# A change to a kernel

A Trainium2 kernel in raw Bass for eight cores. Each change is traced through the code before it is run; then its result is given, and at the end why.

## The inputs

From the reference program:

~~~python
D_MODEL = 1024
BATCH = 8
SEQ = 2048
DEPTH = 1
HG_HEADS = 4
HG_KEY_DIM = 128
HG_VAL_DIM = 128
HG_KEY_WIDTH = HG_HEADS * HG_KEY_DIM
HG_VAL_WIDTH = HG_HEADS * HG_VAL_DIM
HG_CHUNK = 64
ATT_GROUPS = ((128, 1), (512, 4), (2048, 16))
N_ATT_GROUPS = 3
ATT_HEADS = 8
ATT_HEAD_DIM = 64
ATT_WIDTH = ATT_HEADS * ATT_HEAD_DIM
ATT_BLOCK = 128
ALIBI_MAX = 8.0
D_FF = 2816
IN_SIZES = (HG_KEY_WIDTH, HG_KEY_WIDTH, HG_VAL_WIDTH, HG_VAL_WIDTH, N_ATT_GROUPS * 3 * ATT_WIDTH, D_MODEL, D_MODEL)
IN_COLS = sum(IN_SIZES)
EPS = 1e-6
NEG_INF = -1e30
kernel_name = "hybrid_hgrn2_dilated_alibi_macaron"
def setup_inputs(seed: int = 0) -> dict:
    key = jax.random.key(seed)
    ks = jax.random.split(key, 16)
    def nrm(k, shape, scale):
        return jax.random.normal(k, shape, jnp.float32) * scale
    return {
        "x": nrm(ks[0], (BATCH, SEQ, D_MODEL), 1.0),
        "ffn1_norm": 1.0 + nrm(ks[1], (DEPTH, D_MODEL), 0.02),
        "ffn1_w_gate_up": nrm(ks[2], (DEPTH, D_MODEL, 2 * D_FF), D_MODEL ** -0.5),
        "ffn1_w_down": nrm(ks[3], (DEPTH, D_FF, D_MODEL), D_FF ** -0.5),
        "mix_norm": 1.0 + nrm(ks[4], (DEPTH, D_MODEL), 0.02),
        "w_in": nrm(ks[5], (DEPTH, D_MODEL, IN_COLS), D_MODEL ** -0.5),
        "hg_lower_bounds": nrm(ks[6], (DEPTH + 1, HG_KEY_WIDTH), 0.1),
        "hg_out_norm": 1.0 + nrm(ks[7], (DEPTH, HG_VAL_WIDTH), 0.02),
        "w_branch_hg": nrm(ks[8], (DEPTH, HG_VAL_WIDTH, D_MODEL), HG_VAL_WIDTH ** -0.5),
        "w_branch_att": nrm(ks[9], (DEPTH, ATT_WIDTH, D_MODEL), ATT_WIDTH ** -0.5),
        "w_out": nrm(ks[10], (DEPTH, D_MODEL, D_MODEL), D_MODEL ** -0.5),
        "ffn2_norm": 1.0 + nrm(ks[11], (DEPTH, D_MODEL), 0.02),
        "ffn2_w_gate_up": nrm(ks[12], (DEPTH, D_MODEL, 2 * D_FF), D_MODEL ** -0.5),
        "ffn2_w_down": nrm(ks[13], (DEPTH, D_FF, D_MODEL), D_FF ** -0.5),
        "final_norm": 1.0 + nrm(ks[14], (D_MODEL,), 0.02),
    }
~~~

## The kernel

This version passes the check below. Parts that the changes do not touch are left out, as marked.

~~~python
import bisect
from contextlib import ExitStack
import numpy as np
import concourse.bass as bass
import concourse.mybir as mybir
from concourse.bass_utils import run_bass_kernel_spmd
F32 = mybir.dt.float32
BF16 = mybir.dt.bfloat16
AF = mybir.ActivationFunctionType
ALU = mybir.AluOpType
S = 2048
D = 1024
DFF = 2816
NJ = DFF // 128
EPS = 1e-6
NCORES = 8
ATT_GROUPS = ((128, 1), (512, 4), (2048, 16))
NEG = -30000.0
FFN_GROUPS = ((0, 1, 2, 3, 4, 5, 6), (7, 8, 9, 10, 11, 12, 13), (14, 15, 16, 17, 18, 19, 20, 21))
GMAX = 8
SEM_NS = 80.0
PE_TAIL_NS = 190.0
DMA_NS = 2000.0
DMA_BYTES_PER_NS = 300.0
class Tok:
    __slots__ = ("w", "r", "tw", "tr")
    def __init__(self):
        self.w = None
        self.r = {}
        self.tw = 0.0
        self.tr = 0.0
def toks(*shape):
    if len(shape) == 1:
        return [Tok() for _ in range(shape[0])]
    return [toks(*shape[1:]) for _ in range(shape[0])]
def flat(ts):
    out = []
    for t in ts:
        if isinstance(t, (list, tuple)):
            out.extend(flat(t))
        else:
            out.append(t)
    return out
class DSem:
    def __init__(self, h):
        self.h = h
        self.count = 0
class Stream:
    def __init__(self, name, gen, bias):
        self.name = name
        self.gen = gen
        self.bias = bias
        self.chunk = None
        self.gate = None
        self.done = False
class Prog:
    ENG = ("pe", "act", "dve", "pool", "sp")
    def __init__(self, nc, stack):
# ... lines 59 to 64 left out
        self.esem = {e: stack.enter_context(nc.semaphore("es_" + e)) for e in self.ENG}
        self.nds = 0
        self.chunk = []
        self.events = set()
        self.clk = {e: 0.0 for e in self.ENG}
        self.clk["dma"] = 0.0
    def dsem(self):
        self.nds += 1
        return DSem(self.stack.enter_context(self.nc.semaphore("ds%d" % self.nds)))
    def op(self, eng, fn, reads, writes, ns):
        self.chunk.append(("c", eng, [(fn, flat(reads), flat(writes))], ns, None))
    def dma(self, q, items, ds, nbytes):
        self.chunk.append(("d", q, [(fn, flat(r), flat(w)) for fn, r, w in items], nbytes, ds))
    def ready(self, o):
        kind, eng, items = o[0], o[1], o[2]
        t = 0.0
        for fn, reads, writes in items:
            for k in reads:
                if k.w is not None and not (eng == "pe" and k.w[0] == "E" and k.w[1] == "pe"):
                    t = max(t, k.tw)
            for k in writes:
                if k.w is not None and not (eng == "pe" and k.w[0] == "E" and k.w[1] == "pe"):
                    t = max(t, k.tw)
                t = max(t, k.tr)
        return t
    def start_of(self, chunk):
        t = self.clk[chunk[0][1]]
        for o in chunk:
            t = max(t, self.ready(o))
        return t
# ... lines 95 to 145 left out
    def wait_all(self, eng, evs):
        self.ops[eng].append(dict(waits=list(evs), fn=None, kind="w"))
# ... lines 148 to 183 left out
    def _resolve(self, ev):
        ns = self.need_sorted[ev[1]]
        return self.evval[ev[1]][ns[bisect.bisect_left(ns, ev[2])]]
# ... lines 187 to 216 left out
            def _(h):
                run("pe", h)
            @block.scalar
            def _(h):
                run("act", h)
            @block.vector
            def _(h):
                run("dve", h)
            @block.gpsimd
            def _(h):
                run("pool", h)
            @block.sync
            def _(h):
                run("sp", h)
def build_program():
    nc = bass.Bass("TRN2", target_bir_lowering=False)
    def dram(name, shape, kind="ExternalInput"):
        return nc.dram_tensor(name, list(shape), F32, kind=kind).ap()
# ... lines 235 to 246 left out
    with ExitStack() as st:
        P = Prog(nc, st)
        def sbuf(name, shape, dt):
            return st.enter_context(nc.sbuf_tensor("s_" + name, list(shape), dt))
        vecs = sbuf("vecs", [128, 48], F32)
        cstb = sbuf("cstb", [128, 640], BF16)
        ones_bf = sbuf("ones_bf", [128, 128], BF16)
# ... lines 254 to 256 left out
        sq = [sbuf("sq%d" % i, [128, 512], BF16) for i in range(2)]
        lnv = sbuf("lnv", [128, 512], F32)
        banks = [st.enter_context(nc.psum_tensor("bank%d" % i, [128, 512], F32)) for i in range(8)]
        base = -(-nc.sbuf_base // 64) * 64
        H0, X0 = base, base + 65536 + 32768
        placed = []
        def place(name, shape, dt, off, *ts):
            size = int(np.prod(shape[1:])) * (4 if dt == F32 else 2)
            assert off + size <= nc.sbuf_top, (name, off + size - nc.sbuf_top)
            h = nc.alloc_sbuf_tensor_at("s_" + name, list(shape), dt, offset=off)
            mine = flat(ts)
            for lo, hi, old in placed:
                if lo < off + size and off < hi:
                    for t in mine:
                        for o in old:
                            for key, ev in list(o.r.items()) + ([] if o.w is None else [(o.w[1] if o.w[0] == "E" else ("D", id(o.w[1])), o.w)]):
                                if key not in t.r or t.r[key][2] < ev[2]:
                                    t.r[key] = ev
                            t.tr = max(t.tr, o.tw, o.tr)
            placed.append((off, off + size, mine))
            return h
        def mm_ns(n):
            return max(n, 64) / 2.4 + 3.0
        def act_ns(n):
            return (200.0 + n) / 1.2
        def MM(out, lhsT, rhs, start, stop, reads, writes, n=512, skip=False):
            P.op("pe", lambda h: h.matmul(out, lhsT=lhsT, rhs=rhs, start=start, stop=stop, skip_group_check=skip), reads, writes, mm_ns(n))
        def TR(out, in_, ident_, reads, writes):
            P.op("pe", lambda h: h.transpose(out, in_, ident_), reads, writes, mm_ns(128))
        def ACT(out, in_, func, reads, writes, n=512, **kw):
            P.op("act", lambda h: h.activation(out=out, in_=in_, func=func, **kw), reads, writes, act_ns(n))
        def TT(eng, out, in0, in1, op, reads, writes, ns=690.0):
            P.op(eng, lambda h: h.tensor_tensor(out=out, in0=in0, in1=in1, op=op), reads, writes, ns)
        def STT(out, in0, scalar, in1, op0, op1, reads, writes, ns=720.0):
            P.op("dve", lambda h: h.scalar_tensor_tensor(out=out, in0=in0, scalar=scalar, in1=in1, op0=op0, op1=op1), reads, writes, ns)
        def TS(eng, out, in0, s1, s2, op0, op1, reads, writes, ns):
            P.op(eng, lambda h: h.tensor_scalar(out=out, in0=in0, scalar1=s1, scalar2=s2, op0=op0, op1=op1), reads, writes, ns)
        def CP(eng, out, in_, reads, writes, ns=690.0):
            P.op(eng, lambda h: h.tensor_copy(out=out, in_=in_), reads, writes, ns)
        def MS(eng, ap, val, writes, ns=300.0):
            P.op(eng, lambda h: h.memset(ap, val), (), writes, ns)
        def _dfn(out, in_):
            return lambda h: h.dma_start(out=out, in_=in_)
        def DMAG(q, items, ds, nbytes):
            P.dma(q, [(_dfn(o, i), r, w) for (o, i, r, w) in items], ds, nbytes)
        def DMA(q, out, in_, ds, nbytes, reads=(), writes=()):
            DMAG(q, [(out, in_, reads, writes)], ds, nbytes)
        hT_t = toks(8, 4)
        xn_t = toks(8, 4)
        vecs_t, cst_t, ones_t, oml_t, lbd_t, lnoml_t, lnv_t, rstd_t = toks(8)
        sq_t = toks(2)
        bt = toks(8)
# ... lines 309 to 317 left out
        def tsl(tt):
            return slice(tt * 512, (tt + 1) * 512)
        def setup():
            DMA("sp", vecs[:], vecs_d, P.dsem(), 24576, writes=[vecs_t])
            MS("dve", ones_bf[:], 1.0, [ones_t])
            TT("dve", lbd[:], vecs[:, 40:44], vecs[:, 36:40], ALU.subtract, [vecs_t], [lbd_t], 150.0)
            ACT(oml[:], lbd[:], AF.Sigmoid, [lbd_t], [oml_t], 4)
            ACT(lnoml[:], oml[:], AF.Ln, [oml_t], [lnoml_t], 4)
# ... lines 326 to 342 left out
        def norm_stream(tag, gcol, inplace, after):
            for tt in range(4):
                for c in range(8):
                    yield "h%s_%d_%d" % (tag, c, tt)
                    h_ = box["hT"]
                    ACT(sq[c % 2][:], h_[:, tt, c, :], AF.Square, [hT_t[c][tt]], [sq_t[c % 2]])
                    yield None
                    MM(banks[7][:], ones_bf[:], sq[c % 2][:], c == 0, c == 7, [sq_t[c % 2], ones_t], [bt[7]])
                    yield None
                ACT(lnv[:], banks[7][:], AF.Ln, [bt[7]], [lnv_t], scale=1.0 / D, bias=EPS)
                yield None
                ACT(banks[6][:], lnv[:], AF.Exp, [lnv_t], [bt[6]], scale=-0.5)
                yield None
                for c in range(8):
                    o_, ot = (h_[:, tt, c, :], hT_t[c][tt]) if inplace else (xnT[:, c, tsl(tt)], xn_t[c][tt])
                    STT(o_, h_[:, tt, c, :], vecs[:, gcol + c:gcol + c + 1], banks[6][:], ALU.mult, ALU.mult,
                        [hT_t[c][tt], bt[6], vecs_t], [ot], 745.0)
                    yield None
# ... lines 361 to 368 left out
        def spill(tt):
            DMA("sp", hsp_d[tt], box["hT"][:, tt, :, :].rearrange("p c t -> p (c t)"), P.dsem(), 2097152,
                reads=[hT_t[c][tt] for c in range(8)], writes=[hsp_t[tt]])
        out_ds = [P.dsem() for _ in range(8)]
        def store(tt, q):
            DMA("sp", outT_d[tt, :, q * 2048:(q + 1) * 2048], box["hT"][:, tt, q * 4:(q + 1) * 4, :].rearrange("p c t -> p (c t)"),
                out_ds[tt * 2 + q], 1048576, reads=[hT_t[c][tt] for c in range(q * 4, (q + 1) * 4)])
        ffn_box = {}
        def ffn_pre(which):
            wgu_t = toks(3)
            wgu_sb = [place("wgu%d_%d" % (which, i), [128, 2048], BF16, X0 + i * 4096, wgu_t[i]) for i in range(3)]
            ds_wgu = [P.dsem() for _ in range(3)]
            def load_wgu(j):
                DMA("pool", wgu_sb[j % 3][:], wgu_d[which][j], ds_wgu[j % 3], 1048576, writes=[wgu_t[j % 3]])
            ffn_box[which] = {"load": load_wgu, "sb": wgu_sb, "t": wgu_t}
            return ffn_box[which]
        def ffn_stream(which, xtag, htag):
            wd = wd_d[which]
            act_t, wd_t, sg_t = toks(GMAX, 4), toks(GMAX), toks(2)
            if which == 1:
                pre = ffn_pre(1)
                for j in range(3):
                    pre["load"](j)
                    yield None
            else:
                yield "pre0"
            load_wgu, wgu_sb, wgu_t = ffn_box[which]["load"], ffn_box[which]["sb"], ffn_box[which]["t"]
            sg = [place("sg%d_%d" % (which, i), [128, 512], F32, X0 + 12288 + i * 2048, sg_t[i]) for i in range(2)]
            ds_wd = P.dsem()
            cnt = {"b": 0, "d": 0}
            def gate_up(j, jj, tt):
                w = wgu_sb[j % 3]
                ts = tsl(tt)
                s_ = cnt["b"] % 2
                gb, ub = s_, 2 + s_
                cnt["b"] += 1
                for kc in range(8):
                    MM(banks[gb][:], w[:, kc * 128:(kc + 1) * 128], xnT[:, kc, ts], kc == 0, kc == 7,
                       [wgu_t[j % 3], xn_t[kc][tt]], [bt[gb]])
                yield None
                for kc in range(8):
                    MM(banks[ub][:], w[:, (8 + kc) * 128:(9 + kc) * 128], xnT[:, kc, ts], kc == 0, kc == 7,
                       [wgu_t[j % 3], xn_t[kc][tt]], [bt[ub]])
                yield None
                ACT(sg[s_][:], banks[gb][:], AF.Silu, [bt[gb]], [sg_t[s_]])
                yield None
                TT("dve", actT[:, jj, ts], sg[s_][:], banks[ub][:], ALU.mult, [sg_t[s_], bt[ub]], [act_t[jj][tt]])
                yield None
            def down(grp, m, tt):
                n = len(grp)
                db = 4 + cnt["d"] % 2
                cnt["d"] += 1
                for jj in range(n):
                    MM(banks[db][:], wd_sb[:, jj, m * 128:(m + 1) * 128], actT[:, jj, tsl(tt)], jj == 0, jj == n - 1,
                       [wd_t[jj], act_t[jj][tt]], [bt[db]])
                yield None
                h_ = box["hT"]
                STT(h_[:, tt, m, :], banks[db][:], 0.5, h_[:, tt, m, :], ALU.mult, ALU.add,
                    [bt[db], hT_t[m][tt]], [hT_t[m][tt]], 690.0)
                yield None
            if which == 1:
                yield "w_free"
            actT = place("actT%d" % which, [128, GMAX, S], BF16, X0 + 32768, act_t)
            for tt in range(4):
                yield "xn%s_%d" % (xtag, tt)
                for j in range(3):
                    yield from gate_up(j, j, tt)
            if which == 1:
                yield "w_done"
            wd_sb = place("wd%d" % which, [128, GMAX, 1024], BF16, X0 + 16384, wd_t)
            for gi, grp in enumerate(FFN_GROUPS):
                for jj, j in enumerate(grp):
# ... lines 441 to 450 left out
                if gi < 2:
# ... lines 452 to 454 left out
                    P.events.add("dn%d_%d" % (which, gi))
                else:
                    P.events.add("gu%d_done" % which)
                    for tt in range(4):
# ... lines 459 to 461 left out
            P.events.add("ffn%d_done" % which)
        ring = {}
        def hg_load():
            yield "dn0_1"
            whg_t = toks(8)
            whg_sb = place("whg", [128, 8, 2048], BF16, X0 + 65536, whg_t)
            ring["whg"] = (whg_sb, whg_t)
            for i in (0, 1, 2, 3, 4, 5, 6, 7):
                DMA("pool", whg_sb[:, i, :], whg_d[i], P.dsem(), 1048576, writes=[whg_t[i]])
                yield None
        def hg_proj():
            yield "gu0_done"
            T_t = toks(4)
            rmask_t, = toks(1)
            qg_t, kg_t, sog_t, dcs_t = toks(2), toks(2), toks(2), toks(2)
            v_t = toks(2, 4)
            T = [place("T%d" % i, [128, 512], F32, X0 + i * 2048, T_t[i]) for i in range(4)]
            qg = [place("qg%d" % i, [128, 512], BF16, X0 + 8192 + i * 1024, qg_t[i]) for i in range(2)]
            kg = [place("kg%d" % i, [128, 512], BF16, X0 + 10240 + i * 1024, kg_t[i]) for i in range(2)]
            sog = [place("sog%d" % i, [128, 512], BF16, X0 + 12288 + i * 1024, sog_t[i]) for i in range(2)]
            rmask = place("rmask", [128, 512], BF16, X0 + 14336, rmask_t)
            dcs = [place("dcs%d" % i, [128, 8], F32, X0 + 15360 + i * 32, dcs_t[i]) for i in range(2)]
            vt = [place("v%d" % i, [128, 4, 512], BF16, X0 + 98304 + i * 4096, v_t[i]) for i in range(2)]
            ring["hg"] = (qg, kg, sog, dcs, vt, qg_t, kg_t, sog_t, dcs_t, v_t)
            whg_sb, whg_t = ring["whg"]
            T1, T2, T3, T4 = T
            T1_t, T2_t, T3_t, T4_t = T_t
            MS("dve", rmask[:], 1.0, [rmask_t])
            MS("dve", rmask[:, 0:512:64], 0.0, [rmask_t])
            yield None
            B = 0
            def wcol(s_, kc, hh):
                col = kc * 512 + hh * 128
                return whg_sb[:, 2 * s_ + col // 2048, col % 2048:col % 2048 + 128], whg_t[2 * s_ + col // 2048]
            def proj(s_, hh, tt):
                for half in range(2):
                    for kc in range(half * 4, half * 4 + 4):
                        w, wt = wcol(s_, kc, hh)
                        MM(banks[B][:], w, xnT[:, kc, tsl(tt)], kc == 0, kc == 7, [wt, xn_t[kc][tt]], [bt[B]])
                    yield None
            for tt in range(4):
# ... lines 503 to 505 left out
                for i in range(4):
                    t0 = tt * 512 + i * 128
                    for half in range(2):
                        for kc in range(half * 4, half * 4 + 4):
                            wi = 4 + kc // 4
                            MM(banks[B][:], xnT[:, kc, t0:t0 + 128], whg_sb[:, wi, (kc % 4) * 512:(kc % 4 + 1) * 512], kc == 0, kc == 7,
                               [whg_t[wi], xn_t[kc][tt]], [bt[B]])
                        yield None
                    if P.clk["act"] < P.clk["dve"]:
                        ACT(vt[tt % 2][:, i, :], banks[B][:], AF.Copy, [bt[B]], [v_t[tt % 2][i]])
                    else:
                        CP("dve", vt[tt % 2][:, i, :], banks[B][:], [bt[B]], [v_t[tt % 2][i]])
                    yield None
                for hh in range(4):
                    u = tt * 4 + hh
                    b = u % 2
                    if u >= 2:
                        yield "hb_%d" % (u - 2)
                    yield from proj(1, hh, tt)
                    ACT(T1[:], banks[B][:], AF.Exp, [bt[B]], [T1_t])
                    yield None
                    ACT(T1[:], T1[:], AF.Ln, [T1_t], [T1_t], bias=1.0)
                    yield None
                    ACT(T2[:], T1[:], AF.Exp, [T1_t, lnoml_t], [T2_t], scale=-1.0, bias=lnoml[:, hh:hh + 1])
                    yield None
                    ACT(T3[:], T2[:], AF.Ln, [T2_t], [T3_t], scale=-1.0, bias=1.0)
                    yield None
                    yield from proj(0, hh, tt)
                    P.op("dve", lambda h: h.tensor_tensor_scan(out=T4[:], data0=rmask[:], data1=T3[:], initial=0.0,
                                                               op0=ALU.mult, op1=ALU.add), [rmask_t, T3_t], [T4_t], 1230.0)
                    yield None
                    ACT(T3[:], T4[:], AF.Exp, [T4_t], [T3_t])
                    yield None
                    ACT(T1[:], T4[:], AF.Exp, [T4_t], [T1_t], scale=-1.0)
                    yield None
                    TT("dve", qg[b][:], banks[B][:], T3[:], ALU.mult, [bt[B], T3_t], [qg_t[b]])
                    yield None
                    CP("dve", dcs[b][:], T3[:, 63:512:64], [T3_t], [dcs_t[b]], 200.0)
                    yield None
                    TT("pool", kg[b][:], T2[:], T1[:], ALU.mult, [T2_t, T1_t], [kg_t[b]], 1270.0)
                    yield None
                    P.events.add("hp_%d" % u)
                    yield from proj(3, hh, tt)
                    ACT(T4[:], banks[B][:], AF.Exp, [bt[B]], [T4_t], scale=-1.0)
                    yield None
                    ACT(T4[:], T4[:], AF.Ln, [T4_t], [T4_t], bias=1.0)
                    yield None
                    ACT(T4[:], T4[:], AF.Exp, [T4_t], [T4_t], scale=-1.0)
                    yield None
                    TT("dve", sog[b][:], T4[:], banks[B][:], ALU.mult, [T4_t, bt[B]], [sog_t[b]])
                    yield None
                    P.events.add("hq_%d" % u)
            P.events.add("hproj_done")
        def hg_state():
            yield "ffn0_done"
            yield "hp_0"
            kgk_t, scm_t, lnS_t = toks(3)
            lnS = place("lnS", [128, 512], F32, X0 + 22528, lnS_t)
            S_t = toks(4, 2)
            Sb_t = toks(2, 7)
            Sl_t = toks(4, 2)
            kgk = place("kgk", [128, 512], BF16, X0 + 24576, kgk_t)
            scm = place("scm", [128, 512], BF16, X0 + 25600, scm_t)
            S32 = [place("S32_%d" % i, [128, 2, 128], F32, X0 + 26624 + i * 1024, S_t[i]) for i in range(4)]
            Sb = [place("Sb%d" % i, [128, 7, 128], BF16, X0 + 30720 + i * 1792, Sb_t[i]) for i in range(2)]
            Sl = [place("Sl%d" % i, [128, 2, 128], BF16, X0 + 34304 + i * 512, Sl_t[i]) for i in range(4)]
            y_hg = place("y_hg", [128, 4, S], BF16, X0 + 38912, yhg_t)
            ring["y_hg"] = y_hg
            qg, kg, sog, dcs, vt, qg_t, kg_t, sog_t, dcs_t, v_t = ring["hg"]
            B1, B2 = 1, 2
            b1bf = banks[B1].bitcast(BF16)
            for tt in range(4):
                for hh in range(4):
                    u = tt * 4 + hh
                    b = u % 2
                    vb = tt % 2
                    hc = slice(hh * 128, (hh + 1) * 128)
                    yield "hp_%d" % u
                    for q in range(4):
                        TR(b1bf[:, q * 128:(q + 1) * 128], kg[b][:, q * 128:(q + 1) * 128], ident, [kg_t[b], cst_t], [bt[B1]])
                    yield None
                    CP("dve", kgk[:], b1bf[:, 0:512], [bt[B1]], [kgk_t], 410.0)
                    yield None
                    for q in range(4):
                        qs = slice(q * 128, (q + 1) * 128)
                        MM(banks[B2][:, qs], kg[b][:, qs], qg[b][:, qs], True, True, [kg_t[b], qg_t[b]], [bt[B2]], 128)
                    yield None
                    TT("dve", scm[:], banks[B2][:], mask4, ALU.mult, [bt[B2], cst_t], [scm_t])
                    yield None
                    for q in range(4):
                        for half in range(2):
                            hs = slice(half * 64, (half + 1) * 64)
                            MM(banks[(B1, B2)[half]][:, q * 128:(q + 1) * 128], kgk[hs, q * 128:(q + 1) * 128], vt[vb][hs, q, hc],
                               True, True, [kgk_t, v_t[vb][q]], [bt[(B1, B2)[half]]], 64)
                    yield None
                    for ci in range(8):
                        c = tt * 8 + ci
                        if c == 31:
                            continue
                        pb = (B1, B2)[ci % 2]
                        pc = banks[pb][:, (ci // 2) * 128:(ci // 2 + 1) * 128]
                        new, old = S32[hh][:, c % 2, :], S32[hh][:, (c - 1) % 2, :]
                        if c == 0:
                            CP("dve", new, pc, [bt[pb]], [S_t[hh][0]], 300.0)
                        else:
                            dt_, di = (dcs[b][:, ci - 1:ci], dcs_t[b]) if ci > 0 else (ring["dlast%d" % hh][0], ring["dlast%d" % hh][1])
                            STT(new, old, dt_, pc, ALU.mult, ALU.add, [S_t[hh][(c - 1) % 2], bt[pb], di], [S_t[hh][c % 2]], 420.0)
                        yield None
                        so, so_t = (Sb[b][:, ci, :], Sb_t[b][ci]) if ci < 7 else (Sl[hh][:, tt % 2, :], Sl_t[hh][tt % 2])
                        TS("pool", so, new, dcs[b][:, ci:ci + 1], 1.0, ALU.mult, ALU.mult, [S_t[hh][c % 2], dcs_t[b]], [so_t], 483.0)
                        yield None
                    if tt < 3:
                        if tt == 0:
                            dl_t, = toks(1)
                            dl = place("dl%d" % hh, [128, 1], F32, X0 + 15424 + hh * 32, dl_t)
                            ring["dlast%d" % hh] = (dl[:, 0:1], dl_t)
                        CP("dve", ring["dlast%d" % hh][0], dcs[b][:, 7:8], [dcs_t[b]], [ring["dlast%d" % hh][1]], 120.0)
                        yield None
                    yield "hq_%d" % u
                    for q in range(4):
                        qs = slice(q * 128, (q + 1) * 128)
                        MM(banks[B1][:, qs], vt[vb][:, q, hc], scm[:, qs], True, False, [v_t[vb][q], scm_t], [bt[B1]], 128)
                        for half in range(2):
                            ci = 2 * q + half
                            if tt == 0 and ci == 0:
                                continue
                            so, so_t = (Sb[b][:, ci - 1, :], Sb_t[b][ci - 1]) if ci > 0 else (Sl[hh][:, (tt - 1) % 2, :], Sl_t[hh][(tt - 1) % 2])
                            MM(banks[B1][:, ci * 64:(ci + 1) * 64], so, qg[b][:, ci * 64:(ci + 1) * 64], False, half == 1,
                               [so_t, qg_t[b]], [bt[B1]], 64)
                        yield None
                    ACT(scm[:], banks[B1][:], AF.Square, [bt[B1]], [scm_t])
                    yield None
                    MM(banks[B2][:], ones_bf[:], scm[:], True, True, [scm_t, ones_t], [bt[B2]])
                    yield None
                    ACT(lnS[:], banks[B2][:], AF.Ln, [bt[B2]], [lnS_t], scale=1.0 / 128, bias=EPS)
                    yield None
                    ACT(lnS[:], lnS[:], AF.Exp, [lnS_t], [lnS_t], scale=-0.5)
                    yield None
                    TT("dve", lnS[:], banks[B1][:], lnS[:], ALU.mult, [bt[B1], lnS_t], [lnS_t])
                    yield None
                    STT(y_hg[:, hh, tsl(tt)], lnS[:], vecs[:, 32 + hh:33 + hh], sog[b][:], ALU.mult, ALU.mult,
                        [lnS_t, sog_t[b], vecs_t], [yhg_t[hh][tt]], 750.0)
                    yield None
                    P.events.add("hb_%d" % u)
            P.events.add("hg_done")
        def geom(g):
            window, d = ATT_GROUPS[g]
            nb = S // (128 * d)
            units = [(r, nk) for r in range(d) for nk in range(nb)]
            nq = [256 if nk + 1 < nb else 128 for (r, nk) in units]
            groups, cur, w_ = [], [], 0
            for u in range(16):
                if w_ + nq[u] > 512:
                    groups.append(cur)
                    cur, w_ = [], 0
                cur.append(u)
                w_ += nq[u]
            groups.append(cur)
            gof, pcol = {}, {}
            for m, grp in enumerate(groups):
                off = 0
                for u in grp:
                    gof[u] = m
                    pcol[u] = (m % 4) * 512 + off
                    off += nq[u]
            return d, nb, units, nq, groups, gof, pcol
        at = {}
        def at_load():
            yield "ffn0_done"
            yield "norm1_done"
            w_t, b_t = toks(3), toks(2)
            at["w"] = [place("watt%d" % i, [128, 1024], BF16, X0 + 16384 + i * 2048, w_t[i]) for i in range(3)]
            at["b"] = [place("bias0", [128, 2, 256], F32, X0 + 106496, b_t[0]), place("bias1", [128, 2, 256], F32, X0 + 36864, b_t[1])]
            at["w_t"], at["b_t"] = w_t, b_t
            dsw, dsb = [P.dsem() for _ in range(3)], [P.dsem() for _ in range(2)]
            qR_t, kR_t, vT_t, va_t, vone_t = toks(2, 4), toks(2, 4), toks(4), toks(2, 16), toks(2)
            tmp_t, pT_t, acc_t = toks(2), toks(2, 4), toks(2)
            at["qR"] = [place("qR%d" % i, [128, S], BF16, H0 + i * 4096, qR_t[i]) for i in range(2)]
            at["kR"] = [place("kR%d" % i, [128, S], BF16, H0 + 8192 + i * 4096, kR_t[i]) for i in range(2)]
            at["va"] = [place("vaug%d" % i, [128, 16, 2, 128], BF16, H0 + 16384 + i * 8192, va_t[i], vone_t[i]) for i in range(2)]
            at["acc"] = place("acc", [128, 2, S], F32, H0 + 32768, acc_t)
            at["vT"] = place("vT", [128, S], BF16, H0 + 49152, vT_t)
            at["tmp"] = [place("tmp%d" % i, [128, 512], F32, H0 + 53248 + i * 2048, tmp_t[i]) for i in range(2)]
            at["pT"] = [place("pT%d" % i, [128, 2048], BF16, H0 + 57344 + i * 4096, pT_t[i]) for i in range(2)]
            at.update(qR_t=qR_t, kR_t=kR_t, vT_t=vT_t, va_t=va_t, vone_t=vone_t, tmp_t=tmp_t, pT_t=pT_t, acc_t=acc_t)
            for b in range(2):
                MS("dve", at["va"][b][:, :, :, 64:128], 1.0, [va_t[b], vone_t[b]], 1200.0)
                yield None
            P.events.add("at_ready")
            for k in range(12):
                hp, g = k // 3, k % 3
                if k >= 2:
                    yield "units_%d" % (k - 2)
                DMA("sp", at["b"][k % 2][:], biasT_d[hp, g].rearrange("p (a i) -> p a i", a=2), dsb[k % 2], 262144, writes=[b_t[k % 2]])
                yield None
                P.events.add("bias_%d" % k)
                for s_ in range(3):
                    if k >= 1:
                        yield "part_%d_%d" % (k - 1, s_)
                    DMA("pool", at["w"][s_][:], watt_d[hp, g, s_], dsw[s_], 524288, writes=[w_t[s_]])
                    yield None
                    P.events.add("watt_%d_%d" % (k, s_))
        def at_proj():
            yield "at_ready"
            cntb = {"n": 0}
            def nextb():
                cntb["n"] += 1
                return (3, 2)[cntb["n"] % 2] if "hg_done" in P.events and "at_projdone" not in P.events else 3
            qR, kR, va, vT = at["qR"], at["kR"], at["va"], at["vT"]
            def res_out(t, d, tt):
                L4 = 512 // d
                return t.rearrange("p (r l) -> p r l", r=d)[:, :, tt * L4:(tt + 1) * L4]
            def res_in(bank_ap, d):
                return bank_ap.rearrange("p (l r) -> p r l", r=d)
            for k in range(12):
# ... lines 721 to 726 left out
                for s_ in range(3):
# ... lines 728 to 730 left out
                    for tt in range(4):
                        B = nextb()
                        for half in range(2):
                            for kc in range(half * 4, half * 4 + 4):
                                MM(banks[B][:], w[:, kc * 128:(kc + 1) * 128], xnT[:, kc, tsl(tt)], kc == 0, kc == 7, [wt, xn_t[kc][tt]], [bt[B]])
                            yield None
                        ACT(res_out(dst[:, :], d, tt), res_in(banks[B][:, :], d), AF.Copy, [bt[B]], [dst_t[tt]], scale=sc)
                        yield None
                    P.events.add("part_%d_%d" % (k, s_))
                for u4 in range(4):
                    B = nextb()
# ... lines 742 to 745 left out
                    yield None
                    ACT(va[b][:, u4 * 4:(u4 + 1) * 4, :, 0:64], bbf[:, 0:512].rearrange("p (u a e) -> p u a e", u=4, a=2), AF.Copy,
                        [bt[B]], at["va_t"][b][u4 * 4:(u4 + 1) * 4])
                    yield None
                P.events.add("proj_%d" % k)
        def at_units():
# ... lines 752 to 755 left out
            SB = (4, 5)
            cnt = {"p": 0}
            for k in range(12):
                hp, g = k // 3, k % 3
# ... lines 760 to 763 left out
                d, nb, units, nq, groups, gof, pcol = geom(g)
                def score_pair(m):
                    grp = groups[m]
                    off = 0
                    for u in grp:
                        r, nk = units[u]
                        t0 = nk * 128 * d + r
                        c_ = u * 128
                        ktts = sorted(set([t0 // 512, (t0 + 127 * d) // 512]))
                        qtts = sorted(set(range(t0 // 512, (t0 + (nq[u] - 1) * d) // 512 + 1)))
                        for a in range(2):
                            hs = slice(a * 64, (a + 1) * 64)
                            MM(banks[SB[a]][:, off:off + nq[u]], kR[b][hs, c_:c_ + 128], qR[b][hs, c_:c_ + nq[u]], True, True,
                               [kR_t[b][t] for t in ktts] + [qR_t[b][t] for t in qtts], [bt[SB[a]]], nq[u] // 2)
                        off += nq[u]
                    yield None
                    c0 = pcol[grp[0]]
                    for a in range(2):
                        base_ = bsb[:, a, 0:1]
                        ps_ = base_.ap[0][0]
                        if d == 16:
                            parts = [(0, off, bass.AP(bsb, base_.offset, [[ps_, 128], [0, off // 128], [1, 128]]), 128)]
                        elif off == 512:
                            parts = [(0, 512, bass.AP(bsb, base_.offset, [[ps_, 128], [0, 2], [1, 256]]), 256)]
                        else:
                            parts = [(0, 256, bsb[:, a, 0:256], 0), (256, 384, bsb[:, a, 0:128], 0)]
                        for lo, hi, bap, i_ in parts:
                            o_ap, i_ap = tmp[a][:, lo:hi], banks[SB[a]][:, lo:hi]
                            if i_:
                                o_ap, i_ap = o_ap.rearrange("p (u i) -> p u i", i=i_), i_ap.rearrange("p (u i) -> p u i", i=i_)
                            TT("dve", o_ap, i_ap, bap, ALU.add, [bt[SB[a]], bst], [tmp_t[a]], (150.0 + hi - lo) / 0.96)
                        yield None
                    for a in range(2):
                        ACT(pT[a][:, c0:c0 + off], tmp[a][:, 0:off], AF.Exp, [tmp_t[a]], [pT_t[a][m % 4]], off)
                        yield None
                def pv(a, j):
                    pvb = 6 + cnt["p"] % 2
                    cnt["p"] += 1
                    if d == 16:
                        mms = [(4 * j + q4, 0, 128, q4 * 128) for q4 in range(4)]
                    else:
                        mms = [(4 * j + q4, 0, 256, q4 * 128) for q4 in range(3)] + [(4 * j + 3, 0, 128, 384)]
                        if units[4 * j][1] > 0:
                            mms.append((4 * j - 1, 128, 256, 0))
                    for x_, (u, p0, p1, o0) in enumerate(mms):
                        MM(banks[pvb][:, o0:o0 + p1 - p0], va[b][:, u, a, :], pT[a][:, pcol[u] + p0:pcol[u] + p1],
                           x_ == 0, x_ == len(mms) - 1, [va_t[b][u], vone_t[b], pT_t[a][gof[u] % 4]], [bt[pvb]], p1 - p0, True)
                    yield None
                    if d == 1:
                        if hp > 0:
                            yield "fin_%d_%d" % (hp - 1, a)
                        CP("dve", acc[:, a, j * 512:(j + 1) * 512], banks[pvb][:, :], [bt[pvb]], [acc_t[a]])
                    else:
                        if d == 4:
                            dst = acc[:, a, j:j + 4 * 511 + 1:4]
                            src = banks[pvb][:, :]
                        else:
                            dst = acc[:, a, :].rearrange("p (i r) -> p r i", r=16)[:, 4 * j:4 * j + 4, :]
                            src = banks[pvb][:, :].rearrange("p (r i) -> p r i", r=4)
                        TT("dve", dst, dst, src, ALU.add, [bt[pvb], acc_t[a]], [acc_t[a]], 1067.0)
                    yield None
                emitted = -1
                for j in range(4):
                    need = min(gof[4 * j + 3] + 1, len(groups) - 1)
                    for m in range(emitted + 1, need + 1):
                        yield from score_pair(m)
                    emitted = max(emitted, need)
                    for a in range(2):
                        yield from pv(a, j)
                P.events.add("units_%d" % k)
            P.events.add("units_done")
        def at_fin():
            yield "at_ready"
            acc, acc_t = at["acc"], at["acc_t"]
            fin_t, = toks(1)
            fin = place("fin", [128, 512], F32, X0 + 63488, fin_t)
            y01 = place("yatt01", [128, 2, S], BF16, X0 + 55296, yatt_t[0:2])
            ys = [(y01, 0), (y01, 1), None, None]
            for hp in range(4):
                yield "units_%d" % (3 * hp + 2)
                if hp == 2:
                    yield "hg_done"
                    y23 = place("yatt23", [128, 2, S], BF16, X0 + 28672, yatt_t[2:4])
                    ys[2], ys[3] = (y23, 0), (y23, 1)
                for a in range(2):
                    for tt in range(4):
                        ts = tsl(tt)
                        ACT(fin[0:64, :], acc[64:128, a, ts], AF.Ln, [acc_t[a]], [fin_t])
                        yield None
                        ACT(fin[0:64, :], fin[0:64, :], AF.Exp, [fin_t], [fin_t], scale=-1.0)
                        yield None
                        TT("dve", ys[hp][0][a * 64:(a + 1) * 64, ys[hp][1], ts], acc[0:64, a, ts], fin[0:64, :], ALU.mult,
                           [acc_t[a], fin_t], [yatt_t[hp][tt]])
                        yield None
                    P.events.add("fin_%d_%d" % (hp, a))
            ring["yatt"] = ys
            P.events.add("at_done")
        mg = {}
        def merge_part(which):
            yield ("hg_done", "m0_done")[which]
            if which == 0:
                mg["mT"] = place("mT", [128, 8, S], BF16, X0 + 65536, mT_t)
            wm_t, sA_t = toks(2), toks(2)
            wm = [place("wm%d_%d" % (which, i), [128, 1536], BF16, X0 + which * 6144 + i * 3072, wm_t[i]) for i in range(2)]
            sA = [place("sA%d_%d" % (which, i), [128, 512], F32, X0 + 12288 + i * 2048, sA_t[i]) for i in range(2)]
            ds = [P.dsem() for _ in range(2)]
            mT = mg["mT"]
            gbs, bbs = (((0, 0), (1, 1)), ((0, 1), (2, 3)))[which]
            def ysrc(c, ts):
                if which == 0:
                    return ring["y_hg"][:, c, ts], yhg_t[c]
                y, i = ring["yatt"][c]
                return y[:, i, ts], yatt_t[c]
            def load(dm):
                DMA("pool", wm[dm % 2][:], wm_d[which][dm], ds[dm % 2], 786432, writes=[wm_t[dm % 2]])
# ... lines 879 to 881 left out
            for dm in range(8):
# ... lines 883 to 886 left out
                for tt in range(4):
# ... lines 888 to 890 left out
                    gb, bb = gbs[x], bbs[x]
                    for half in range(2):
                        for kc in range(half * 4, half * 4 + 4):
                            MM(banks[gb][:], w[:, kc * 128:(kc + 1) * 128], xnT[:, kc, ts], kc == 0, kc == 7, [wt, xn_t[kc][tt]], [bt[gb]])
                        yield None
                    if which == 1 and n == 1:
                        yield "at_done"
                    for c in range(4):
                        y_, yt = ysrc(c, ts)
                        MM(banks[bb][:], w[:, (8 + c) * 128:(9 + c) * 128], y_, c == 0, c == 3, [wt, yt[tt]], [bt[bb]])
                    yield None
                    ACT(sA[x][:], banks[gb][:], AF.Tanh, [bt[gb]], [sA_t[x]], scale=0.5)
                    yield None
                    if which == 0:
                        STT(mT[:, dm, ts], sA[x][:], 1.0, banks[bb][:], ALU.add, ALU.mult, [sA_t[x], bt[bb]], [mT_t[dm][tt]])
                    else:
                        STT(sA[x][:], sA[x][:], 1.0, banks[bb][:], ALU.add, ALU.mult, [sA_t[x], bt[bb]], [sA_t[x]])
                        yield None
                        TT("dve", mT[:, dm, ts], sA[x][:], mT[:, dm, ts], ALU.add, [sA_t[x], mT_t[dm][tt]], [mT_t[dm][tt]])
                    yield None
            P.events.add("m%d_done" % which)
            if which == 1:
                P.events.add("m_done")
        def wout_load():
            yield "at_done"
            yield "hg_done"
            wo_t = toks(2)
            ring["wo"] = ([place("wo0", [128, 4096], BF16, X0 + 98304, wo_t[0]), place("wo1", [128, 4096], BF16, X0 + 20480, wo_t[1])], wo_t)
            for i in range(2):
                DMAG("pool", [(ring["wo"][0][i][:, q * 2048:(q + 1) * 2048], wo_d[i, :, q * 2048:(q + 1) * 2048], (), [wo_t[i]]) for q in range(2)],
                     P.dsem(), 2097152)
                yield None
# ... lines 923 to 932 left out
        def wout():
            yield "w_loaded"
            yield "m_done"
            P.events.add("w_free")
            wo, wo_t = ring["wo"]
            mT = mg["mT"]
            n = 0
            for tt in range(4):
                for m in range(8):
                    db = 4 + n % 2
                    n += 1
                    for dm in range(8):
                        MM(banks[db][:], wo[dm // 4][:, (dm % 4) * 1024 + m * 128:(dm % 4) * 1024 + (m + 1) * 128], mT[:, dm, tsl(tt)],
                           dm == 0, dm == 7, [wo_t[dm // 4], mT_t[dm][tt]], [bt[db]])
                        if dm == 3:
                            yield None
                    yield None
                    h_ = box["hT"]
                    STT(h_[:, tt, m, :], banks[db][:], 0.5, h_[:, tt, m, :], ALU.mult, ALU.add, [bt[db], hT_t[m][tt]], [hT_t[m][tt]], 690.0)
                    yield None
                    P.events.add("h2_%d_%d" % (m, tt))
            P.events.add("w_done")
        def ffn2_stream():
            yield "m_done"
            yield from ffn_stream(1, "2", "3")
        setup()
        P.commit(P.chunk)
        P.chunk = []
        P.schedule([
            Stream("x", load_x(), 0.0),
            Stream("n0", norm_stream("0", 0, False, None), -300.0),
            Stream("ffn0", ffn_stream(0, "0", "1"), 0.0),
            Stream("n1", norm_stream("1", 8, False, spill), -300.0),
            Stream("hgl", hg_load(), -100.0),
            Stream("hs", hg_state(), -500.0),
            Stream("hp", hg_proj(), -400.0),
            Stream("al", at_load(), -100.0),
            Stream("au", at_units(), -300.0),
            Stream("af", at_fin(), -350.0),
            Stream("ap", at_proj(), 0.0),
            Stream("m0", merge_part(0), 100.0),
            Stream("m1", merge_part(1), 0.0),
            Stream("wl", wout_load(), -100.0),
            Stream("w", wout(), 0.0),
            Stream("n2", norm_stream("2", 16, False, None), -300.0),
            Stream("ffn1", ffn2_stream(), 50.0),
            Stream("n3", norm_stream("3", 24, True, store), -300.0),
        ])
        P.wait_all("sp", [("D", d_, d_.count) for d_ in out_ds])
        P.emit()
    return nc
def _const_tables():
    cst = np.zeros((128, 640), np.float32)
    cst[:, 0:128] = np.eye(128, dtype=np.float32)
    s = np.arange(128)[:, None]
    t = np.arange(128)[None, :]
    for q in range(4):
        cst[:, 128 + q * 128:256 + q * 128] = ((s <= t) & (s // 64 == t // 64)).astype(np.float32)
    n_heads = 24
    slopes = np.exp2(-8.0 * np.arange(1, n_heads + 1, dtype=np.float32) / n_heads).astype(np.float32)
    biasT = np.zeros((4, 3, 128, 2, 256), np.float32)
    j = np.arange(128)[:, None].astype(np.float32)
    i = np.arange(128)[None, :].astype(np.float32)
    for hp in range(4):
        for g, (window, d) in enumerate(ATT_GROUPS):
            for a in range(2):
                sl = slopes[g * 8 + hp * 2 + a]
                biasT[hp, g, :, a, 0:128] = np.where(i >= j, -sl * (d * (i - j)), NEG)
                biasT[hp, g, :, a, 128:256] = np.where(i <= j, -sl * (d * (i + 128.0 - j)), NEG)
    return cst, biasT.reshape(4, 3, 128, 512)
def _prep_weights(inp):
    f = lambda a: np.ascontiguousarray(a, dtype=np.float32)
    out = {}
    for tag, kgu, kd in (("1", "ffn1_w_gate_up", "ffn1_w_down"), ("2", "ffn2_w_gate_up", "ffn2_w_down")):
        W = np.asarray(inp[kgu])[0]
# ... lines 1008 to 1036 left out
_NC_CACHE = {}
def _get_nc():
    if 0 not in _NC_CACHE:
        _NC_CACHE[0] = build_program()
    return _NC_CACHE[0]
def kernel(**inputs):
    x = np.asarray(inputs["x"], dtype=np.float32)
    shared = _prep_weights(inputs)
    nc = _get_nc()
    in_maps = []
    for b in range(NCORES):
        m = dict(shared)
        m["xT"] = np.ascontiguousarray(x[b].reshape(4, 512, 8, 128).transpose(0, 3, 2, 1).reshape(4, 128, 4096))
        in_maps.append(m)
    res = run_bass_kernel_spmd(nc, in_maps, core_ids=list(range(NCORES)))
    out = np.stack([r["outT"].reshape(4, 128, 8, 512).transpose(0, 3, 2, 1).reshape(S, D) for r in res.results], axis=0)
    return np.ascontiguousarray(out.astype(np.float32))
~~~

## The check

Each version is built for the chip and then run in the instruction-level simulator with its race detector on. The run must end, and the outputs must be finite and agree with the reference within bounds. A version can fail by a data race, a semaphore race, a deadlock, NaN or inf, wrong values, a read of memory that it has not written, or a refusal by the build. The simulator fills memory that was never written with NaN and refuses most reads of bytes that still belong to an earlier tile. The race detector takes semaphore waits and drains, with what follows from them, as order. Queue order serves between TensorE's matmuls and transposes, except in the row-tile case below; on another engine it does not order a compute instruction's write after an earlier compute instruction's read, whatever the distance. It also counts as data races, when nothing orders them, two engines on one PSUM bank and 32-partition quadrant, reads included; two matmuls from different row tiles of one tiling mode into one bank and quadrant; and two Pool instructions in which different Q7 cores both read or both write the same 16 partitions, the cores being counted from each operand's start partition. A wait on an engine's compute instruction covers its earlier compute instructions. Most reads of SBUF or PSUM bytes last written under another tensor's name are refused, padding included.

## Change 1, to the kernel above

~~~diff
--- before.py
+++ after.py
@@ -565,12 +565,14 @@
             Sb_t = toks(2, 7)
             Sl_t = toks(4, 2)
             kgk = place("kgk", [128, 512], BF16, X0 + 24576, kgk_t)
-            scm = place("scm", [128, 512], BF16, X0 + 25600, scm_t)
+            scm0 = place("scm", [128, 512], BF16, X0 + 25600, scm_t)
+            scms = [(scm0, scm_t), (sq[1], sq_t[1])]
             S32 = [place("S32_%d" % i, [128, 2, 128], F32, X0 + 26624 + i * 1024, S_t[i]) for i in range(4)]
             Sb = [place("Sb%d" % i, [128, 7, 128], BF16, X0 + 30720 + i * 1792, Sb_t[i]) for i in range(2)]
             Sl = [place("Sl%d" % i, [128, 2, 128], BF16, X0 + 34304 + i * 512, Sl_t[i]) for i in range(4)]
             y_hg = place("y_hg", [128, 4, S], BF16, X0 + 38912, yhg_t)
             ring["y_hg"] = y_hg
+            ring["hs"] = (scms, Sb, Sl, Sb_t, Sl_t, lnS, lnS_t, y_hg)
             qg, kg, sog, dcs, vt, qg_t, kg_t, sog_t, dcs_t, v_t = ring["hg"]
             B1, B2 = 1, 2
             b1bf = banks[B1].bitcast(BF16)
@@ -581,6 +583,9 @@
                     vb = tt % 2
                     hc = slice(hh * 128, (hh + 1) * 128)
                     yield "hp_%d" % u
+                    if u == 1:
+                        yield "norm1_done"
+                    scm, scm_t = scms[b]
                     for q in range(4):
                         TR(b1bf[:, q * 128:(q + 1) * 128], kg[b][:, q * 128:(q + 1) * 128], ident, [kg_t[b], cst_t], [bt[B1]])
                     yield None
@@ -621,28 +626,49 @@
                             ring["dlast%d" % hh] = (dl[:, 0:1], dl_t)
                         CP("dve", ring["dlast%d" % hh][0], dcs[b][:, 7:8], [dcs_t[b]], [ring["dlast%d" % hh][1]], 120.0)
                         yield None
-                    yield "hq_%d" % u
+                    P.events.add("hs_%d" % u)
+        def hg_out():
+            yield "norm1_done"
+            yield "hs_0"
+            o = ring["hs"]
+            scms, Sb, Sl, Sb_t, Sl_t, lnS, lnS_t, y_hg = o
+            qg, kg, sog, dcs, vt, qg_t, kg_t, sog_t, dcs_t, v_t = ring["hg"]
+            BO = 7
+            for tt in range(4):
+                for hh in range(4):
+                    u = tt * 4 + hh
+                    b = u % 2
+                    vb = tt % 2
+                    hc = slice(hh * 128, (hh + 1) * 128)
+                    yield "hs_%d" % u
+                    scm, scm_t = scms[b]
                     for q in range(4):
                         qs = slice(q * 128, (q + 1) * 128)
-                        MM(banks[B1][:, qs], vt[vb][:, q, hc], scm[:, qs], True, False, [v_t[vb][q], scm_t], [bt[B1]], 128)
+                        MM(banks[BO][:, qs], vt[vb][:, q, hc], scm[:, qs], True, False, [v_t[vb][q], scm_t], [bt[BO]], 128)
                         for half in range(2):
                             ci = 2 * q + half
                             if tt == 0 and ci == 0:
                                 continue
                             so, so_t = (Sb[b][:, ci - 1, :], Sb_t[b][ci - 1]) if ci > 0 else (Sl[hh][:, (tt - 1) % 2, :], Sl_t[hh][(tt - 1) % 2])
-                            MM(banks[B1][:, ci * 64:(ci + 1) * 64], so, qg[b][:, ci * 64:(ci + 1) * 64], False, half == 1,
-                               [so_t, qg_t[b]], [bt[B1]], 64)
-                        yield None
-                    ACT(scm[:], banks[B1][:], AF.Square, [bt[B1]], [scm_t])
-                    yield None
-                    MM(banks[B2][:], ones_bf[:], scm[:], True, True, [scm_t, ones_t], [bt[B2]])
-                    yield None
-                    ACT(lnS[:], banks[B2][:], AF.Ln, [bt[B2]], [lnS_t], scale=1.0 / 128, bias=EPS)
+                            MM(banks[BO][:, ci * 64:(ci + 1) * 64], so, qg[b][:, ci * 64:(ci + 1) * 64], False, half == 1,
+                               [so_t, qg_t[b]], [bt[BO]], 64)
+                        yield None
+                    if P.clk["act"] < P.clk["dve"]:
+                        ACT(lnv[:], banks[BO][:], AF.Copy, [bt[BO]], [lnv_t])
+                    else:
+                        CP("dve", lnv[:], banks[BO][:], [bt[BO]], [lnv_t])
+                    yield None
+                    ACT(sq[0][:], lnv[:], AF.Square, [lnv_t], [sq_t[0]])
+                    yield None
+                    MM(banks[BO][:], ones_bf[:], sq[0][:], True, True, [sq_t[0], ones_t], [bt[BO]])
+                    yield None
+                    ACT(lnS[:], banks[BO][:], AF.Ln, [bt[BO]], [lnS_t], scale=1.0 / 128, bias=EPS)
                     yield None
                     ACT(lnS[:], lnS[:], AF.Exp, [lnS_t], [lnS_t], scale=-0.5)
                     yield None
-                    TT("dve", lnS[:], banks[B1][:], lnS[:], ALU.mult, [bt[B1], lnS_t], [lnS_t])
-                    yield None
+                    TT("dve", lnS[:], lnv[:], lnS[:], ALU.mult, [lnv_t, lnS_t], [lnS_t])
+                    yield None
+                    yield "hq_%d" % u
                     STT(y_hg[:, hh, tsl(tt)], lnS[:], vecs[:, 32 + hh:33 + hh], sog[b][:], ALU.mult, ALU.mult,
                         [lnS_t, sog_t[b], vecs_t], [yhg_t[hh][tt]], 750.0)
                     yield None
@@ -797,7 +823,7 @@
                         ACT(pT[a][:, c0:c0 + off], tmp[a][:, 0:off], AF.Exp, [tmp_t[a]], [pT_t[a][m % 4]], off)
                         yield None
                 def pv(a, j):
-                    pvb = 6 + cnt["p"] % 2
+                    pvb = 6 + cnt["p"] % 2 if "hg_done" in P.events else 6
                     cnt["p"] += 1
                     if d == 16:
                         mms = [(4 * j + q4, 0, 128, q4 * 128) for q4 in range(4)]
@@ -966,6 +992,7 @@
             Stream("hgl", hg_load(), -100.0),
             Stream("hs", hg_state(), -500.0),
             Stream("hp", hg_proj(), -400.0),
+            Stream("ho", hg_out(), -500.0),
             Stream("al", at_load(), -100.0),
             Stream("au", at_units(), -300.0),
             Stream("af", at_fin(), -350.0),
~~~

### Trace

1. The diff, hunk by hunk.
- Hunk 1: `scm` becomes `scms`: slot 0 is the placed `scm0` (X0+25600, `scm_t`), slot 1 is `sq[1]` with `sq_t[1]`; both [128,512] BF16. `ring["hs"]` exports the buffers.
- Hunk 2: `hg_state` gates on `"norm1_done"` at u == 1 and picks `scms[b]`.
- Hunk 3: `hg_state` ends a unit with event `hs_u`. New stream `hg_out` does the output matmuls in bank 7, copies to `lnv`, squares into `sq[0]`, sums into bank 7, uses `lnS`; the `hq_u` gate moves before the last STT; `hb_u` and `hg_done` now come from `hg_out`.
- Hunk 4: `pv` uses bank 6 only until `hg_done`, then 6 or 7.
- Hunk 5: stream "ho" is registered.

2. `schedule`, `commit`, `_waits`, `emit`, the tail of `norm_stream` (where `norm1_done` may be set) and the gates at the head of the `hg_proj` and `at_units` loops are left out. From the printed lines, tokens order accesses in commit order where at least one of the two is a write, and gates restrict the commit order.

3. Does `hg_state` overwrite slot b before `hg_out` has used it? The gate is `yield "hp_%d" % u`. In `hg_proj`, `if u >= 2: yield "hb_%d" % (u - 2)` comes before `hp_u`, and `hb_(u-2)` follows the last STT of `hg_out` for u-2.
- u=0: `scm0`, Sb[0]; u=1: `sq[1]`, Sb[1]; both first uses.
- u=2: slot 0 again, after `hb_0`. u=9: slot 1, after `hb_7`. u=15: slot 1, after `hb_13`.
The readers of u-2 are committed first, so the writes wait on them through `scm_t`, `Sb_t[b]`. The same gate covers `qg[b]`, `kg[b]`, `sog[b]`, `dcs[b]`.

4. `Sl[hh]`: unit u writes slot tt%2 at ci=7 and `hg_out` reads slot (tt-1)%2 at ci=0. For hh=0: u=4 reads slot 0, written at u=0; slot 0 is rewritten at u=8, after `hb_6`, which follows u=4 in `hg_out`. At tt=3, c=31 is skipped and u=12 reads slot 0 from u=8. No overlap.

5. `vt[vb]`: `hg_out` reads `vt[tt%2]` up to u=4tt+3. `hg_proj` rewrites it for tt+2 after its unit 4tt+7, which passed `hb_(4tt+5)`. For tt=0, `hb_5` follows u=3. Closed by the printed gate, whatever lines 503 to 505 add.

6. Do `sq[0]`, `sq[1]`, `lnv` and bank 7 clash with the norm streams? n1 uses all four. `hg_out` opens with `yield "norm1_done"`, and the first write to `sq[1]` (u=1) sits behind the same gate; u=0 uses `scm0`. The name is already a gate in `at_load`. n2 waits on `h2_c_tt` from `wout`, behind `m_done`; merge 1 waits `m0_done`, merge 0 waits `hg_done`. So n2 starts after all of `hg_out`. The tokens `sq_t`, `lnv_t`, `bt[7]` are the norm streams' own, so hardware waits carry over. Each buffer is written under its own name first: `sq[1]` by the `scm` TT, `lnv` by the copy, `sq[0]` by Square.

7. Bank 7 against attention. The expression parses as `(6 + cnt["p"] % 2) if "hg_done" in P.events else 6`. `hg_done` is added after the last STT of `hg_out` (context line `P.events.add("hg_done")` now closes that function), so `pv` takes bank 7 only after u=15 is traced, and waits through `bt[7]`. With bank 6 twice in a row: `pv` is one generator, matmuls, then the evacuation, then the next `pv`, ordered by `bt[6]`. n1's use of bank 6 ends before `at_load` passes `norm1_done`.

8. Bank 7 inside `hg_out`, one unit.
- PE: q=0 start on columns 0:128, accumulate on 0:64 (skipped at tt=0) and 64:128; q=1 starts on 128:256. The Trainium skill, page "PSUM — Partial Sum Buffer", states that a starting matmul clears the written-bits of the bank, not the data; group q is complete before q+1 starts, so earlier columns survive.
- Copy to `lnv` reads `bt[7]`; the `ones_bf` matmul writes `bt[7]` and waits on that read; Ln reads it; the next unit's first matmul waits on Ln.
- ACT and DVE reads of bank 7: a DVE copy and the ACT Ln have the PE write between them, ordered both ways by `bt[BO]`. The final TT now reads `lnv`, not PSUM.
All matmuls use 128 contraction rows, so there is no row-tile pair.

9. Banks 1 and 2 stay with `hg_state`. Removed with the block: the ACT and PE accesses that separated units. Now u+1's transposes write `bt[B1]` directly after the DVE STT reads of u, a write after read carried by the token. Before, the output matmul had the same relation. On bank 2 the score matmul waits for the STT reads. The row-tile matmuls (rows 0:64 to bank 1, 64:128 to bank 2) each follow a DVE read of that bank, which waited for the earlier PE writes.

10. `nextb` and merge 0 take banks 2, 0, 1 after `hg_done`. `hg_done` follows `hs_15`, which follows all of `hg_state`. `y23` at X0+28672 and merge buffers are placed after `hg_done`, and `place` inherits the events of the old tokens, now including `hg_out`'s reads of Sb and Sl.

11. Same-engine neighbours. ACT: Copy to `lnv` then Square of `lnv` is a read after write on `lnv_t`; the Trainium skill, page "VectorE: DVE Perf Modes", warns that such reads need a semaphore. `ready` exempts only PE after PE; `_waits` is not printed. The next unit's DVE copy into `lnv` follows the DVE TT that reads it: a write after read on one engine, declared on `lnv_t`. `lnS`: Ln of u+1 writes after the STT read of u, declared on `lnS_t`.

12. Deadlock in the gates? `hs_0` needs `ffn0_done`, `hp_0`. `hg_out` u needs `norm1_done`, `hs_u`, `hq_u`. `hq_u` needs `hb_(u-2)` from u = 2 on. `norm1_done` depends on the `h1` events of ffn0, not on hg streams. `yield None` followed by `yield "hq_u"` has the form already printed in `at_load` and `pv`, so an empty chunk before a gate is not new. Chain: hb_0 → hp_2 → hs_2, hq_2 → hb_2. No cycle; device waits point only to earlier commits.

13. Values and legality. Square of the fp32 copy into bf16 `sq[0]`, sum by ones, Ln with 1/128, Exp −0.5, times `lnv`, times gain and `sog`: the same arithmetic as before. The TT has two fp32 SBUF inputs, both from partition 0. Copies read one PSUM operand on ACT or DVE. No new allocation, no new semaphore. The names `scm, scm_t` are passed as arguments, so closures bind the current slot.

14. Weighing. No printed line leaves a fault. The riskiest new access is `hg_out`'s use of bank 7, `lnv` and `sq` shared with n1 and `pv`; it is closed by `yield "norm1_done"` and the `"hg_done" in P.events` condition, with slot reuse closed by `yield "hb_%d" % (u - 2)`. Residual risk lies in the unprinted wait generation for the same-engine `lnv` rewrite. The forecast is a pass.

Verdict before the run: it passes the check (chance of passing: 85 in 100).

### Result

The version passed the check.

## Why change 1 passed

A near version failed with a data race:

~~~text
PsumBankConflict: PSUM bank conflict (core 0): DVE READ(bank7) and the earlier Activation READ(bank7) both use PSUM bank 7, partitions 0-31, and nothing orders them: the earlier instruction is Activation instruction #214 and engine DVE is only synchronized with Activation instructions through #211.
Prior Instruction I-10884 : ACT Activation out=[dt.bfloat16@s_sq0_set:[[512, 128], [1, 512]]] in=[dt.float32@bank7_set:[[512, 128], [1, 512]], 0, 1, 0] func=ActivationFunctionType.Square  update:S[es_act]++1
Current Instruction I-13717 : DVE TensorCopy out=[dt.float32@s_lnv_set:[[512, 128], [1, 512]]] in=[dt.float32@bank7_set:[[512, 128], [1, 512]]]  update:S[es_dve]++1
~~~

From that version to this one:

~~~diff
--- before.py
+++ after.py
@@ -654,10 +654,10 @@
                                [so_t, qg_t[b]], [bt[BO]], 64)
                         yield None
-                    ACT(sq[0][:], banks[BO][:], AF.Square, [bt[BO]], [sq_t[0]])
-                    yield None
                     if P.clk["act"] < P.clk["dve"]:
                         ACT(lnv[:], banks[BO][:], AF.Copy, [bt[BO]], [lnv_t])
                     else:
                         CP("dve", lnv[:], banks[BO][:], [bt[BO]], [lnv_t])
+                    yield None
+                    ACT(sq[0][:], lnv[:], AF.Square, [lnv_t], [sq_t[0]])
                     yield None
                     MM(banks[BO][:], ones_bf[:], sq[0][:], True, True, [sq_t[0], ones_t], [bt[BO]])
~~~

The weak place is bank 7 in `hg_out`, after the output matmuls. Two results are needed from it: the fp32 values and their squares. This version reads the bank once, by `ACT(lnv[:], banks[BO][:], AF.Copy, ...)` or `CP("dve", lnv[:], banks[BO][:], ...)`. It then squares from SBUF: `ACT(sq[0][:], lnv[:], AF.Square, [lnv_t], [sq_t[0]])`.

The near version squared straight from `banks[BO]`, then copied. On the DVE branch, two engines read bank 7 with `bt[BO]` only in their read lists. The message names that pair: I-10884 (Square, `bank7` to `s_sq0`) and I-13717 (TensorCopy, `bank7` to `s_lnv`). DVE was synchronized with Activation only through #211; the Square was #214.

The rule is in the check and in the Trainium skill, page "PSUM — Partial Sum Buffer": two engines on one bank and quadrant collide, reads against reads included, and colliding readers mostly get wrong data. Message and page agree.

The original kernel also read bank 1 on both engines. There the DVE `TT` read `lnS_t`, written by ACT instructions after the Square, so its wait covered that read.

Here the remaining readers, the copy and the Ln, have the `ones_bf` matmul between them, which writes `bt[BO]`. The chip was not run.

The trace in hindsight. The forecast was right. Step 8 decided it: it tested ACT and DVE reads of bank 7 and closed them with the PE write ordered through `bt[BO]`, noting that the final TT reads `lnv`. It did not single out the Square's `lnv` input as the protecting line, and step 14 ranked sharing with n1 and `pv` higher. Steps 6, 7, 11 and 12 rested partly on left-out lines: the loop-head gates, where `norm1_done` is set, and `_waits`. The pass settles, for the simulator only, the doubt on the same-engine `lnv` rewrite and the gate chain.

To carry over. When a change adds a second reader of a PSUM bank on another engine, check that a write or a data dependence orders the two reads, since a token listed only as read by both did not order them here. Check both branches where the evacuating engine is picked at build time.
